# A change to a kernel

A Trainium2 kernel in raw Bass. Each change is traced through the code before it is run; then its result is given, and at the end why.

## The inputs

From the reference program:

~~~python
D_MODEL = 1024
BATCH = 1
SEQ = 256
DEPTH = 2
D_POOL = D_MODEL // 2
POOL_WINDOWS = (2, 4, 8, 16)
N_POOL_GROUPS = len(POOL_WINDOWS)
POOL_GROUP = D_POOL // N_POOL_GROUPS
D_ATTN = D_MODEL // 2
HEAD_DIM = 64
N_HEADS = D_ATTN // HEAD_DIM
DILATED_PATTERNS = ((128, 1), (512, 4), (2048, 16))
Q_BLOCK = 128
D_IN = D_POOL + 3 * D_ATTN
D_FF = 2816
N_EXPERTS = 8
TOP_K = 2
D_FF_EXPERT = 3584
EPS = 1e-6
N_DENSE = (DEPTH + 1) // 2
N_MOE = DEPTH // 2
D_MIX = D_MODEL
N_HEADS_A = 4
N_HEADS_B = 4
N_HEADS_C = D_MIX // HEAD_DIM - N_HEADS_A - N_HEADS_B
ROPE_DIM = HEAD_DIM // 4
ROPE_THETA = 500000.0
MOBA_BLOCK = 256
MOBA_TOPK = 3
DSA_TOPK = 256
IDX_HEADS = 8
IDX_DIM = 64
N_MOD = 9
RMS_EPS = 1e-6
NEG = -1e30
D_IN_2 = sum(SPLIT_SIZES)
_drawn_inputs = setup_inputs
def setup_inputs(seed=0):
    out = dict(first_inputs(seed))
    for name, value in second_inputs(seed + 1).items():
        if name != "x":
            out[name + "_2"] = value
    return out
def setup_inputs(seed=0):
    import zlib
    import numpy as np
    out = dict(_drawn_inputs(seed))
    spreads = {}
    factors = {'b_ada_2': 2.671, 'norm_g_2': 2.771, 'qk_g_2': 8.0, 'out_g_2': 4.263}
    for name, (base, spread) in spreads.items():
        noise = np.random.default_rng([zlib.crc32(name.encode()), seed]).standard_normal(out[name].shape)
        drawn = base * np.exp(spread * noise) if base else spread * noise
        out[name] = __import__('jax').numpy.asarray(drawn.astype(out[name].dtype))
    for name, factor in factors.items():
        out[name] = (out[name] * factor).astype(out[name].dtype)
    return out
~~~

## The kernel

This version passes the check below. Parts that the changes do not touch are left out, as marked.

~~~python
from contextlib import ExitStack
import concourse.bass as bass
import numpy as np
from concourse import mybir
P = 128
T = 256
D = 1024
KB = D // P
TT = T // P
D_FF = 2816
D_FFX = 3584
NE = 8
IDX = 8
NS = 4
TILE = 3072
FB = TILE // KB // P
COLS = FB * P
HD = 64
# ... lines 19 to 28 left out
IN1_F, IN1_V = 4, (256, 256)
# ... lines 30 to 35 left out
QKV_DST = (4, 5, 8, 9, None, None, None, None, 6, 7, 10, 11)
F_ORDER = (8, 9, 10, 11, 12, 0, 1, 2, 3, 4, 5, 6, 7, 13, 17, 14, 18, 15, 19, 16, 20)
# ... lines 38 to 41 left out
FX = D_FFX // P
# ... lines 43 to 50 left out
FFN_STAGE = (2, 5, 6, 9, 10, 13)
MOE_STAGE = 5
HEADS = {0: 0, 1: 2, 2: 3, 5: 6, 6: 7, 7: 9, 8: 10, 9: 11, 10: 13}
HEAD_AT = {n: i for i, n in enumerate(HEADS)}
# ... lines 55 to 61 stand in the diff
SPLIT_INPUTS = ["n0", "c0", "n1", "n2", "c1", "n5", "n6", "c2", "n7", "n8", "n9", "c3", "n10"]
Y_STAGE = (1, 2, 4, 5, 6, 8, 9, 10, 12, 13)
CONST = {}
_at = 0
for _n, _w in (("ident", P), ("headmean", P), ("rot", P), ("after", P),
# ... lines 67 to 80 left out
def build(nc, x_in, wstream, astream, crow, wpool, wrouter, vectors, consts, out):
# ... lines 82 to 87 left out
    with ctx:
        def sb(name, shape, dtype=fp32):
            return ctx.enter_context(nc.sbuf_tensor(name, shape, dtype))
        def sem(name):
            return ctx.enter_context(nc.semaphore(name))
# ... lines 93 to 95 left out
        xT = sb("xT", [P, KB, T])
        hT = sb("hT", [P, KB, T])
        cat = hT
        a_parts = sb("a_parts", [P, 2, KB, T], fp32r)
        a_hi, a_lo = a_parts[:, 0], a_parts[:, 1]
        sq = sb("sq", [P, KB, T])
        proj = sb("proj", [P, 21, T])
# ... lines 103 to 105 left out
        vtok = sb("vtok", [P, TT, 1032])
# ... lines 107 to 110 left out
        st_l = two_heads(proj[:, 8:11, :].rearrange("p k t -> p (k t)"), 0), two_heads(spare, 0)
        sm2 = (sm, sq[:, 4:8, :])
        pT = sb("pT", [P, 4, TT, P])
        small = sb("small", [P, 64])
        rope_t = branch[:, 0:4 * T].rearrange("p (i b t) -> p i b t", i=2, b=2)
        o_sq = sq[:, 0:2, :], proj[:, 6:8, :]
# ... lines 117 to 122 stand in the diff
                st_d[:, 0, 1])
        st_a = two_heads(sm[:, :, :].rearrange("p k t -> p (k t)"), 0), two_heads(spare, 3 * T)
        norm_s = pT[:, 0:2, :, :].rearrange("p a k t -> p a (k t)")
        sg, hid = sm[:, 0:2, :], sm[:, 2:4, :]
        hid_hi = sb("hid_hi", [P, 2, T], fp32r)
        hid_lo = sb("hid_lo", [P, 2, T], fp32r)
        ytok = proj[:, 0:2 * NE, :].rearrange("p (t j k) c -> p t j (k c)", t=TT, j=2)
        diag, gate = proj[:, 2 * NE, :], proj[:, 2 * NE + 1, :]
# ... lines 131 to 157 left out
        ones = sb("ones", [P, P])
# ... lines 159 to 162 left out
        def C(name):
            a, w = CONST[name]
            return cst[:, a:a + w]
        def V(name, i=0, n=None):
            a, w = VEC[name]
            return vec[:, a + i:a + i + (n or 1)]
        ps = ctx.enter_context(nc.psum_tensor("ps", [P, 8, 512], fp32))
        Y = ps[:, 0:4, :].rearrange("p b (h t) -> p (b h) t", h=2)
        SS = ps[:, 6, :]
# ... lines 172 to 176 left out
        hi_ready = sem("hi_ready")
        split_ready = sem("split_ready")
        split_used = sem("split_used")
        ah_ready = sem("ah_ready")
        as_ready = sem("as_ready")
# ... lines 182 to 189 left out
        x_ready = sem("x_ready")
# ... lines 191 to 201 left out
        head_hi = sem("head_hi")
        head_lo = sem("head_lo")
        y_done = sem("y_done")
        norm_root = sem("norm_root")
        normed = sem("normed")
        h_ready = sem("h_ready")
# ... lines 208 to 212 left out
        in_ready = sem("in_ready")
        in_copied = sem("in_copied")
# ... lines 215 to 222 left out
        pt_ready = sem("pt_ready")
        pt_copied = sem("pt_copied")
# ... lines 225 to 287 left out
        qsq_ready = sem("qsq_ready")
        qss_ready = sem("qss_ready")
# ... lines 290 to 295 stand in the diff
        rope_ready = sem("rope_ready")
        il_ready = sem("il_ready")
# ... lines 298 to 325 left out
        UP = 2 * KB * P
# ... lines 327 to 332 left out
        UNITS_BEFORE = [0]
# ... lines 334 to 340 left out
        for tiles in IN_TILES:
            units = []
            for i, (kind, j) in enumerate(tiles):
                n = FB if kind == "f" else TT
                units += [(i, kind, FB * j + b if kind == "f" else (j, b), b == n - 1) for b in range(n)]
# ... lines 346 to 352 stand in the diff
                return UNITS_BEFORE[m] + n - 1
            return max(UNITS_BEFORE[m] + n - 3, 1)
        def tile_half(stage, i, h):
            w = 2 * D if stage in IN_STAGE[:2] and i >= IN1_F else TILE
            return h * w // 2, (h + 1) * w // 2
# ... lines 358 to 370 left out
        def wait_unit(engine, m, u):
            i, last = unit_tile(m, u)
            if last:
                engine.wait_ge(split_used, i + 1)
            else:
                engine.wait_ge(in_ready, not_last[m, u])
# ... lines 377 to 388 left out
        def index_bank(i):
            return 4 + i % 4
# ... lines 391 to 402 stand in the diff
        done = 0
        for stage in Y_STAGE:
            if stage == MOE_STAGE:
                continue
            for k in range(KB):
                last = k == KB - 1 or (stage not in FFN_STAGE and k % FB == FB - 1)
# ... lines 409 to 413 left out
        def _(sp):
# ... lines 415 to 425 left out
            def load(i, up, down):
                s = i % NS
                if up:
                    sp.dma_start(ring[:, s, 0:UP], tile(i, 0, UP)).then_inc(tile_in[s], 16)
                if down:
                    sp.dma_start(ring[:, s, UP:TILE], tile(i, UP, TILE)).then_inc(down_in[s], 16)
            def up_free(i):
# ... lines 433 to 435 left out
                elif stage in FFN_STAGE:
                    sp.wait_ge(split_ready, 2 * SPLITS[stage] + up_part(i - STARTS[stage]) + 1)
# ... lines 438 to 440 left out
            sp.dma_start(xT[:, :, :], x_in).then_inc(x_loaded, 16)
            for i in range(2):
                load(i, True, True)
            for dst, src in ((cst[:, :], consts), (wp[:, :, :], wpool), (wr[:, :, :], wrouter)):
                sp.dma_start(dst, src).then_inc(consts_loaded, 16)
# ... lines 446 to 457 left out
            for a, b in ((0, 6), (6, KB)):
                sp.wait_ge(x_ready, KB * 10 + b)
                sp.dma_start(out[:, a:b, :], xT[:, a:b, :]).then_inc(stored, 16)
            sp.wait_ge(stored, 32)
        @block.gpsimd
        def _(pool):
            nc.gpsimd.memset(ones[:, :], 1.0).then_inc(const_set, 1)
            nc.gpsimd.memset(win[0][:, :, 0:16], 0.0).then_inc(const_set, 1)
            nc.gpsimd.memset(win[1][:, :, 0:16], 0.0).then_inc(const_set, 1)
            nc.gpsimd.memset(upad[:, :, 0:16], 0.0).then_inc(const_set, 1)
# ... lines 468 to 470 left out
            def norm(n):
                if n == 5:
                    pool.sem_inc(pair_ready, 3)
                for i in range(0 if n == 5 else 3):
                    pool.wait_ge(sq_ready, KB * norm_at(n) + 2 * i + 2)
                    nc.gpsimd.tensor_tensor(sq[:, 2 * i, :], sq[:, 2 * i, :], sq[:, 2 * i + 1, :], ALU.add)\
                        .then_inc(pair_ready, 1)
# ... lines 478 to 490 left out
            def windows(m):
# ... lines 492 to 495 left out
                for i, step in enumerate((1, 2, 4, 8)):
                    dst = win[i % 2]
# ... lines 498 to 542 left out
            pool.wait_ge(as_ready, KB * (SPLIT_INPUTS.index("c0") + 1))
# ... lines 544 to 554 left out
            pool.wait_ge(x_ready, KB * 4)
# ... lines 556 to 564 left out
            pool.wait_ge(as_ready, KB * (SPLIT_INPUTS.index("c2") + 1))
# ... lines 566 to 576 left out
        def _(act):
# ... lines 578 to 580 left out
            def head(n, half, unused=True):
                stage, at = HEADS[n], head_part(n, half)
                q = SPLITS[stage]
                act.wait_ge(tile_in[STARTS[stage] % NS], 16 * (STARTS[stage] // NS + 1))
                if at.stop > UP:
                    act.wait_ge(down_in[STARTS[stage] % NS], 16 * (STARTS[stage] // NS + 1))
                if q >= 2 and unused:
                    act.wait_ge(split_used, q - 1)
                nc.scalar.activation(w_hi[:, q % 2, at], ring[:, STARTS[stage] % NS, at], ACT.Copy)\
                    .then_inc(head_hi, 1)
            def inverse_root(dst, log, squares, eps, scale=1.0):
                after(act, "act", nc.scalar.activation(log, squares, ACT.Ln, scale=scale, bias=eps))
# ... lines 593 to 598 stand in the diff
                    head(n, 0)
                    head(n, 1)
                if n == 5:
                    act.wait_ge(both_roots, 1)
# ... lines 603 to 608 stand in the diff
                if early and HEADS[n] not in FFN_STAGE:
# ... lines 610 to 631 stand in the diff
                        if k == 0:
                            act.wait_ge(mod_done, MOD_BATCH[n])
                        shift = mod[:, (n - 5) // 3, 3 * ((n - 5) % 3) * KB + k:
                                    3 * ((n - 5) % 3) * KB + k + 1]
                        nc.scalar.activation(a_hi[:, k, :], sq[:, k, :], ACT.Identity, bias=shift)\
                            .then_inc(ah_ready, 1)
                        if n == 5:
                            nc.scalar.activation(hT[:, k, :], xT[:, k, :], ACT.Square).then_inc(final_sq, 1)
                if n in HEADS:
# ... lines 641 to 647 stand in the diff
                r, q = (STARTS[stage] + 1) % NS, (SPLITS[stage] + 1) % 2
                act.wait_ge(split_used, SPLITS[stage])
                act.wait_ge(tile_in[r], 16 * ((STARTS[stage] + 1) // NS + 1))
                return nc.scalar.activation(w_hi[:, q, at], ring[:, r, at], ACT.Copy)
            def split_input(name, src, ready, before):
                for k in range(KB):
                    act.wait_ge(ready, before + k + 1)
                    nc.scalar.activation(a_hi[:, k, :], src[:, k, :], ACT.Copy).then_inc(ah_ready, 1)
            def hi(stage, i, a, b):
# ... lines 657 to 660 left out
                nc.scalar.activation(w_hi[:, q % 2, a:b], ring[:, (STARTS[stage] + i) % NS, a:b], ACT.Copy)\
                    .then_inc(hi_ready, 1)
            def hi_tile(stage, i):
                if i < STREAM[stage]:
                    for h in range(2):
                        hi_half(stage, i, h)
            def hi_half(stage, i, h):
# ... lines 668 to 670 left out
                hi(stage, i, *tile_half(stage, i, h))
            def hi_outproj(stage):
                for i in range(2, OUTP):
                    hi_tile(stage, i)
            def in_copies(m, first=0, end=None):
# ... lines 676 to 695 stand in the diff
            def key_squares(m):
                act.wait_ge(in_copied, UNITS_BEFORE[m] + 15)
                nc.scalar.activation(hT[:, :, :], proj[:, 0:8, :], ACT.Square)\
                    .then_inc(qsq_ready, 1)
            def key_root(m):
                for g in range(2):
                    dst = hT[:, 4 * g:4 * g + 4, :]
                    act.wait_ge(qss_ready, 2 * (m - 2) + g + 1)
                    inverse_root(dst, dst, ps[:, 4 + 2 * g:6 + 2 * g, :].rearrange("p b (h t) -> p (b h) t", h=2),
                                 V("eps")).then_inc(root_ready, 1)
# ... lines 706 to 729 left out
            def copy_turned(u):
                act.wait_ge(pt_ready, u + 1)
                if u >= 8:
                    tt = u % 2
                    act.wait_ge(o_ready, u)
                    dst = pT[:, :, 0:tt + 1, :]
                    src = ps[:, 6:8, :].rearrange("p b (h k t) -> p (b h) k t", h=2, k=TT)[:, :, 0:tt + 1, :]
                elif u % 2 == 0:
                    dst = pT[:, :, u % 4 // 2, :]
                    src = ps[:, 2:4, :].rearrange("p b (h k t) -> p (b h) k t", h=2, k=TT)[:, :, 0, :]
                else:
                    dst = proj[:, 0:4, :].rearrange("p (a b) t -> p a b t", a=2) if u % 4 == 1 else \
                        proj[:, 4:12, :].rearrange("p (a b) t -> p a b t", a=2)[:, :, 0:2, :]
                    src = ps[:, 2:4, :].rearrange("p a (b t) -> p a b t", b=2)
                nc.scalar.activation(dst, src, ACT.Copy).then_inc(pt_copied, 1)
# ... lines 745 to 748 left out
            def pooled(m):
                for j in range(2):
                    act.wait_ge(z_ready, 2 * m + j + 1)
                    nc.scalar.activation(cat[:, 2 * j:2 * j + 2, :],
                                         ps[:, 6 + j, :].rearrange("p (b t) -> p b t", b=2),
                                         ACT.Copy).then_inc(z_copied, 1)
                act.wait_ge(z_copied, 2 * (m + 1))
                nc.scalar.activation(sq[:, 0:4, :], cat[:, 0:4, :], ACT.Square).then_inc(csq_ready, 1)
            def first_root(m):
                act.wait_ge(css_ready, 2 * m + 1)
                inverse_root(proj[:, 14, :], proj[:, 14, :], SS[:, 0:T], V("eps"), 1.0 / 512).then_inc(cat_root, 1)
            def second_root(m):
                act.wait_ge(css_ready, 2 * m + 2)
                inverse_root(proj[:, 15, :], proj[:, 15, :], ps[:, 7, 0:T], V("eps"), 1.0 / 512).then_inc(cat_root, 1)
            def o_root(m, j):
                dst = o_root_of(j)
# ... lines 765 to 767 left out
            def cat_hi(m, part):
                for k in part:
                    act.wait_ge(cat_ready, KB * m + k + 1)
                    nc.scalar.activation(a_hi[:, k, :], cat[:, k, :], ACT.Copy).then_inc(ah_ready, 1)
# ... lines 772 to 775 left out
            def mixer1(m):
# ... lines 777 to 779 left out
                in_copies(m, 0, 5)
                exps(u)
# ... lines 782 to 787 stand in the diff
                in_copies(m, 10, 13)
                pooled(m)
# ... lines 790 to 818 left out
            def stick_exp(m, pair):
# ... lines 820 to 823 left out
                nc.scalar.activation(st_a[pair % 2], st_z[pair], ACT.Exp, scale=-1.0).then_inc(a_exp, 1)
            def copy_sticks(m, pair):
                act.wait_ge(co_ready, 4 * (m - 2) + pair + 1)
                nc.scalar.activation(sq[:, 4 + pair, :], weigh_bank(pair), ACT.Square).then_inc(co_squares, 1)
                nc.scalar.activation(cat[:, 4 + pair, :], weigh_bank(pair), ACT.Copy).then_inc(co_copied, 1)
# ... lines 829 to 955 left out
            def moe_fast():
                def expert(n_e, r, last=False):
                    for c in range(FX):
# ... lines 959 to 970 left out
                        nc.scalar.activation(hid_hi[:, n % 2, 0:w], ps[:, 6, 0:w], ACT.Copy).then_inc(xhid_hi, 1)
# ... lines 972 to 1000 left out
                        if n_e == 0 and c == TURN + 1:
                            act.wait_ge(gp_ready, 1)
                            nc.scalar.activation(scatter[0:CAP, :], ps[0:CAP, 7, 0:T], ACT.Copy).then_inc(gp_copied, 1)
# ... lines 1004 to 1009 left out
                nc.scalar.activation(ye[0:CAP, 0:512], ps[0:CAP, 2 * ((NE - 1) % 2), :], ACT.Copy).then_inc(ye_ready, 1)
# ... lines 1011 to 1027 left out
            for i in range(4):
                act.wait_ge(ht_ready, i + 1)
                nc.scalar.activation(htok[:, i // 2, (i % 2) * 512:(i % 2 + 1) * 512], ps[:, 4 + i % 2, :],
                                     ACT.Copy).then_inc(ht_copied, 1)
# ... lines 1032 to 1035 left out
            for l in range(2):
# ... lines 1037 to 1040 left out
                norm(7 + 3 * l)
                ffn(3 + 2 * l, FF)
        @block.vector
        def _(dve):
            dve.wait_ge(x_loaded, 16 * 2)
            dve.wait_ge(const_set, 4)
# ... lines 1047 to 1053 stand in the diff
                if n >= 5:
                    s_at = lambda k: 3 * ((n - 5) % 3) * KB + k
                    e = SPLIT_INPUTS.index(f"n{n}")
                elif n < 3:
                    e = SPLIT_INPUTS.index(f"n{n}")
# ... lines 1059 to 1065 stand in the diff
                    dve.wait_ge(second_hi, SECOND_AT[n] + 1)
# ... lines 1067 to 1075 stand in the diff
                        nc.vector.scalar_tensor_tensor(hT[:, k, :], xT[:, k, :], g, norm_s[:, 1, :],
                                                       ALU.mult, ALU.mult).then_inc(h_ready, 1)
                    else:
                        by = both[:, 2 * KB + k:2 * KB + k + 1] if n == 5 else gs[:, n - 5, k:k + 1]
                        nc.vector.scalar_tensor_tensor(sq[:, k, :], xT[:, k, :], by, norm_s[:, 1, :],
                                                       ALU.mult, ALU.mult).then_inc(normed, 1)
                def rest(k):
                    dve.wait_ge(ah_ready, KB * e + k + 1)
                    if n >= 5:
                        dve.wait_ge(normed, KB * (n - 5) + k + 1)
                        at = s_at(k)
                        nc.vector.scalar_tensor_tensor(
# ... lines 1088 to 1097 stand in the diff
                    scaled(0)
# ... lines 1099 to 1110 stand in the diff
                    else:
# ... lines 1112 to 1117 stand in the diff
                nc.vector.tensor_tensor(w_lo[:, q, a:b], ring[:, (STARTS[stage] + i) % NS, a:b],
                                        w_hi[:, q, a:b], ALU.subtract).then_inc(split_ready, 1)
                if free:
                    dve.wait_ge(split_ready, n + 1)
                    dve.sem_inc(tile_used, 1)
            def lo_tiles(stage, tiles):
# ... lines 1124 to 1131 stand in the diff
                    last, count = Y_COUNT[Y_STAGE[r], k | 1]
                    dve.wait_ge(split_used if last else y_done, count)
                    if gate is None:
                        ins = nc.vector.tensor_tensor(xT[:, k, :], xT[:, k, :], Y[:, k, :], ALU.add)
                    else:
                        ins = nc.vector.scalar_tensor_tensor(xT[:, k, :], Y[:, k, :],
# ... lines 1138 to 1143 stand in the diff
                s_ps = ps[:, bank:bank + 2, :].rearrange("p b (h t) -> p (b h) t", h=2)[:, :, 0:nk]
                dve.wait_ge(s_ready, u + 1)
                if u >= 2:
# ... lines 1147 to 1170 left out
            def cat_rest(m, p):
                k = p
                dve.wait_ge(ah_ready, KB * SPLIT_INPUTS.index(f"c{m}") + p + 1)
                dve.wait_ge(cat_ready, KB * m + p + 1)
                nc.vector.tensor_tensor(a_lo[:, k, :], cat[:, k, :], a_hi[:, k, :],
                                        ALU.subtract).then_inc(as_ready, 1)
            def cat_norm(m):
# ... lines 1178 to 1185 left out
                lo_tiles(IN_STAGE[m] + 1, range(2, OUTP))
            def lo_outproj(m, j, h):
                stage = IN_STAGE[m] + 1
                lo(stage, j, h * TILE // 2, (h + 1) * TILE // 2, 2 * (SPLITS[stage] + j) + h, h == 1)
            def mixer1(m):
# ... lines 1191 to 1204 stand in the diff
                lo_outproj(m, 0, 0)
                dve.wait_ge(cat_root, 2 * m + 1)
                for p in range(first):
# ... lines 1208 to 1215 left out
            def mixer2(m):
                l = m - 2
                tiles = STREAM[IN_STAGE[m]]
                def qk_scaled(blocks):
                    for b in blocks:
                        dve.wait_ge(root_ready, 2 * l + b // 4 + 1)
                        nc.vector.scalar_tensor_tensor(proj[:, b, :], proj[:, b, :],
                                                       qkg[:, 4 * l + b // 2:4 * l + b // 2 + 1],
                                                       hT[:, b, :], ALU.mult, ALU.mult).then_inc(qk_ready, 1)
# ... lines 1225 to 1260 left out
                def barred(pair):
# ... lines 1262 to 1267 left out
                    nc.vector.tensor_tensor(st_z[pair], stick_banks(pair),
                                            C("barred").unsqueeze(1).broadcast_to([P, 2, T + P]),
                                            ALU.subtract).then_inc(zm_ready, 1)
# ... lines 1271 to 1278 left out
                def beta(pair):
                    n = 4 * l + pair
                    dve.wait_ge(sp_ready, n + 1)
                    nc.vector.tensor_tensor(st_z[pair], st_kept[pair], st_z[pair], ALU.subtract).then_inc(beta_ready, 1)
# ... lines 1283 to 1671 left out
            def modulation(g):
# ... lines 1673 to 1676 left out
                for n in ((0,), (1, 2), (3,), (4, 5))[g]:
                    l, j = divmod(n, 3)
                    scale = mod[:, l, (3 * j + 1) * KB:(3 * j + 2) * KB]
# ... lines 1680 to 1683 left out
                if g == 0:
                    for i in range(0, 8):
                        nc.vector.tensor_scalar(qkg[:, i:i + 1], V("qk_g", i),
                                                HD ** -0.5 if i % 2 == 0 else 1.0, None, ALU.mult)\
                            .then_inc(mod_step, 1)
                dve.wait_ge(mod_step, 8 + 2 * (1, 3, 4, 6)[g])
                dve.sem_inc(mod_done, 1)
            norm(0)
            mixer1(0)
# ... lines 1693 to 1699 stand in the diff
            residual(2)
            norm(3)
            router()
            moe()
            for l in range(2):
                norm(5 + 3 * l)
                ffn(2 + 2 * l, FF)
                if l == 0:
                    dve.wait_ge(x_ready, KB * 5)
# ... lines 1709 to 1716 left out
        def _(pe):
            mm = nc.tensor.matmul
# ... lines 1719 to 1722 left out
            def mm3(o, stationary, moving, start, stop):
                mm(o, stationary[0], moving[0], start=start, stop=False, skip_group_check=True)
                mm(o, stationary[0], moving[1], start=False, stop=False, skip_group_check=True)
                return mm(o, stationary[1], moving[0], start=False, stop=stop, skip_group_check=True)
            def parts(stage, i, a, b):
                q = (SPLITS[stage] + i) % 2
                return w_hi[:, q, a:b], w_lo[:, q, a:b]
            def wait_half(stage, i, k):
                if k % (KB // 2) == 0:
                    pe.wait_ge(split_ready, 2 * (SPLITS[stage] + i) + k // (KB // 2) + 1)
            def wait_input(name, k):
                pe.wait_ge(as_ready, KB * SPLIT_INPUTS.index(name) + k + 1)
            def norm(n):
                blocks = range(KB) if n == 5 else (0, 2, 6, 4, 7)
                for k in blocks:
                    if k < 6 and n != 5:
                        pe.wait_ge(pair_ready, 3 * norm_at(n) + k // 2 + 1)
                    else:
# ... lines 1741 to 1749 stand in the diff
                    ins = mm(ps[:, FINAL_BANK, 0:T], ones[:, :], hT[:, 2 * i, :], start=i == 0, stop=i == KB // 2 - 1)
                ins.then_inc(final_ss, 1)
# ... lines 1752 to 1771 stand in the diff
                for n, (i, kind, at, last) in enumerate(UNITS[m // 2]):
                    if i:
                        bank = unit_bank(m, n)
                        pe.wait_ge(in_copied, bank_free(m, n))
                        b = (at - FB * (at // FB)) if kind == "f" else at[1]
# ... lines 1777 to 1794 left out
            def between_units1(m, n):
                u = 4 * m
                if n == 4:
# ... lines 1798 to 1803 stand in the diff
                    turned(u, 0)
                if n == 9:
                    pe.wait_ge(pt_copied, u + 1)
                    turned(u + 1, 1)
                if n == 12:
# ... lines 1809 to 1814 left out
                    pe.wait_ge(in_copied, UNITS_BEFORE[m] + 12)
# ... lines 1816 to 1823 left out
            def between_units(m, n):
# ... lines 1825 to 1833 left out
                for j in ROPE_JOBS.get(n, ()):
# ... lines 1835 to 1840 left out
                    else:
                        pe.wait_ge(in_copied, before + b - 8 + w)
# ... lines 1843 to 1846 left out
                for i in INDEX_JOBS.get(n, ()):
# ... lines 1848 to 1854 left out
                    mm(ps[:, index_bank(i), 0:P * (tt + 1)], proj[r:r + HD, 8 + j // 2, tt * P:(tt + 1) * P],
                       proj[r:r + HD, 12, 0:P * (tt + 1)], start=True, stop=True).then_inc(il_ready, 1)
# ... lines 1857 to 1866 left out
                if n == 23:
                    pe.wait_ge(in_copied, before + 19)
# ... lines 1869 to 1936 left out
            def scores(u, tt, qb, kb):
                nk, bank = P * (tt + 1), 0 if u < 8 else 4
# ... lines 1939 to 1954 left out
            def values(u, tt, v0):
# ... lines 1956 to 1960 left out
                bank = 4 + u % 2 if u < 8 else 3
# ... lines 1962 to 2061 left out
            def ffn(f, n, norm_n):
                base, stage = chunks_before(f), FFN_STAGE[f]
                q0 = SPLITS[stage]
                def up(c, r=0):
# ... lines 2066 to 2069 left out
                    for k, g in [(k, g) for k in range(KB) for g in range(2)] if c < 2 else \
# ... lines 2071 to 2078 left out
                        hi, lo = parts(stage, c, at, at + P)
                        bank = gu_bank(c) + g
# ... lines 2081 to 2188 left out
            def moe_fast():
# ... lines 2190 to 2192 left out
                    nc.tensor.transpose(ps[:, 6, 0:CAP], hid[0:CAP, n % 2, 0:P], C("ident")[0:CAP, 0:CAP]).then_inc(xturn_ready, 1)
# ... lines 2194 to 2212 left out
                def down(n, r):
                    b, c, bank = n % 2, n % FX, 2 * (n // FX % 2)
# ... lines 2215 to 2244 left out
                def expert(n_e, r, last=False):
                    for c in range(FX):
# ... lines 2247 to 2254 left out
                        for half in range(2):
                            if last and c == TURN_BACK[half]:
                                pe.wait_ge(mixed_ready, TT)
# ... lines 2258 to 2269 left out
                        if n_e == 0 and c == TURN:
                            pe.wait_ge(gplace_ready, TT)
# ... lines 2272 to 2276 left out
                pe.sem_inc(xdown_done, 2)
                pe.sem_inc(xturn_ready, 2)
# ... lines 2279 to 2286 left out
            def moe():
                pe.wait_ge(place_ready, TT)
                gather(0, 6)
                pe.wait_ge(wide_ready, 1)
                gather(1, 7)
                is_wide = nc.tensor.value_load(wide[0:1, 0:1], min_val=0, max_val=1)
                with nc.tensor.If(is_wide == 0):
# ... lines 2294 to 2304 stand in the diff
            moe()
            for l in range(2):
                norm(5 + 3 * l)
                ffn(2 + 2 * l, FF, 5 + 3 * l)
                norm(6 + 3 * l)
# ... lines 2310 to 2327 left out
def _constants():
    c = np.zeros((P, N_CONST), np.float32)
    def put(name, a):
        at, w = CONST[name]
# ... lines 2332 to 2343 left out
    for tt in range(TT):
# ... lines 2345 to 2356 left out
    cos, sin = np.ones((P, T), np.float32), np.zeros((P, T), np.float32)
# ... lines 2358 to 2373 left out
    at = 0
# ... lines 2375 to 2427 left out
~~~

## The check

Each version is built for the chip and then run in the instruction-level simulator with its race detector on. The run must end, and the outputs must be finite and agree with the reference within bounds. A version can fail by a data race, a semaphore race, a deadlock, NaN or inf, wrong values, a read of memory that it has not written, or a refusal by the build. The simulator fills memory that was never written with NaN and refuses most reads of bytes that still belong to an earlier tile.

## Change 1, to the kernel above

~~~diff
--- before.py
+++ after.py
@@ -55,7 +55,7 @@
 SECOND_AT = {n: i for i, n in enumerate(n for n in HEADS if HEADS[n] in FFN_STAGE)}
 CAT_FIRST = 4
 FINAL_AT = 8
-WARM = 24
+WARM = 30
 FINAL_BANK = 3
 NORM_AFTER = {0: 2, 2: 6, 3: 8, 4: 9}
 SPLITS = [STARTS[i] - (STREAM[MOE_STAGE] if i > MOE_STAGE else 0) for i in range(len(STREAM) + 1)]
@@ -117,6 +117,8 @@
         relu_l = branch[:, 4 * T:12 * T].rearrange("p (b t) -> p b t", b=8)
         select = (sb("select0", [P, P]), sq[:, 3, :])
         top8 = sb("top8", [P, 8])
+        root_of = sb("root_of", [P, TT])
+        root_row = sb("root_row", [P, T])
         st_d = branch[:, 0:4 * 2 * (T + P)].rearrange("p (b i h t) -> p b i h t", b=2, i=2, h=2)
         st_kept = st_d[:, 0, 0], st_d[:, 1, 0], st_d[:, 0, 0], st_d[:, 1, 0]
         st_z = (st_d[:, 0, 1], st_d[:, 1, 1], two_heads(pT[:, :, :, :].rearrange("p a t c -> p (a t c)"), 0),
@@ -290,6 +292,8 @@
         qk_ready = sem("qk_ready")
         rot_ready = sem("rot_ready")
         root_ready = sem("root_ready")
+        token_roots = sem("token_roots")
+        by_token = sem("by_token")
         o_sums = sem("o_sums")
         o_rooted = sem("o_rooted")
         cos_ready = sem("cos_ready")
@@ -346,7 +350,7 @@
             UNITS.append(units)
         def unit_bank(m, n):
             if m < 2:
-                return n if n < 4 else 4 + n % 2
+                return (4, 5, 7, 0)[n] if n < 4 else 4 + n % 2
             return n % 4 if m < 2 or n < 19 else n % 2
         def bank_free(m, n):
             if n >= (4 if m < 2 else 19):
@@ -391,12 +395,20 @@
         def head_part(n, half):
             if HEADS[n] in FFN_STAGE:
                 return slice(half * D, (half + 1) * D)
-            cut = UP if n else TILE // 2
-            return slice(half * cut, cut + half * (TILE - cut))
+            if n == 0:
+                return slice(half * D, (half + 1) * D)
+            return slice(half * UP, UP + half * (TILE - UP))
+        def heads_before(n):
+            return 2 * HEAD_AT[n] + (n > 0)
+        RAW = (0, 2)
+        def h_before(n):
+            return KB * (n // 2)
         def norm_at(n):
             return n - (n > 4)
         def head_half(n, k):
-            if HEADS[n] not in FFN_STAGE and n:
+            if n == 0:
+                return {0: 0, D // COLS: 1, UP // COLS: 2}.get(k)
+            if HEADS[n] not in FFN_STAGE:
                 return {0: 0, UP // COLS: 1}.get(k)
             return {0: 0, KB // 2: 1}.get(k)
         Y_COUNT = {}
@@ -593,6 +605,8 @@
                 return nc.scalar.activation(dst, log, ACT.Exp, scale=-0.5)
             def norm(n):
                 early = n in NORM_AFTER.values()
+                def opened():
+                    act.sem_inc(hi_ready, 1 if HEADS[n] in FFN_STAGE else 2)
                 if n in (2, 5, 6, 8, 9):
                     nc.scalar.preload_act_table_set("natural_log_exp_and_others")
                 if n in HEADS and n and not early:
@@ -603,6 +617,11 @@
                 for k in range(KB):
                     if n:
                         act.wait_ge(x_ready, KB * (n - 1 - (n == 5)) + k + 1)
+                    if n in RAW:
+                        nc.scalar.activation(a_hi[:, k, :], xT[:, k, :], ACT.Identity,
+                                             scale=V("norm_mix", (n // 2) * KB + k)).then_inc(ah_ready, 1)
+                        if n == 0 and k in (1, 3, 5):
+                            head(0, k // 2)
                     nc.scalar.activation(sq[:, k, :], xT[:, k, :], ACT.Square,
                                          scale=both[:, KB + k:KB + k + 1] if n == 5 else D ** -0.5)\
                         .then_inc(sq_ready, 1)
@@ -610,22 +629,21 @@
                     head(n, 1)
                 if n in SECOND_AT:
                     second(n, 0).then_inc(second_hi, 1)
-                if n == 0:
-                    head(n, 0)
+                if n in RAW:
+                    opened()
+                    hi_tile(HEADS[n], 1)
                 act.wait_ge(ss_ready, norm_at(n) + 1)
-                inverse_root(norm_s[:, 1, :], norm_s[:, 0, :], SS[:, 0:T],
+                inverse_root(root_row[:, :] if n in RAW else norm_s[:, 1, :], norm_s[:, 0, :], SS[:, 0:T],
                              both[:, 3 * KB:3 * KB + 1] if n == 5 else V("eps")).then_inc(norm_root, 1)
                 if n == 3:
                     act.wait_ge(both_squares, 1)
                     after(act, "act", nc.scalar.activation(both[:, KB:2 * KB], both[:, 0:KB], ACT.Ln))
                     nc.scalar.activation(both[:, KB:2 * KB], both[:, KB:2 * KB], ACT.Exp, scale=0.5)\
                         .then_inc(both_roots, 1)
-                if n in HEADS:
-                    if n == 0:
-                        head(n, 1)
-                    act.sem_inc(hi_ready, 1 if HEADS[n] in FFN_STAGE else 2)
-                if n < 3:
-                    split_input(f"n{n}", hT, h_ready, KB * n)
+                if n in HEADS and n not in RAW:
+                    opened()
+                if n == 1:
+                    split_input("n1", hT, h_ready, h_before(1))
                 elif n >= 5:
                     for k in range(KB):
                         act.wait_ge(normed, KB * (n - 5) + k + 1)
@@ -641,7 +659,7 @@
                     stage = HEADS[n]
                     if stage in FFN_STAGE:
                         second(n, 1).then_inc(hi_ready, 1)
-                    else:
+                    elif n not in RAW:
                         hi_tile(stage, 1)
             def second(n, half):
                 stage, at = HEADS[n], slice(half * D, (half + 1) * D)
@@ -676,20 +694,23 @@
                 stage = IN_STAGE[m]
                 for n, (i, kind, at, last) in list(enumerate(UNITS[m // 2]))[first:end]:
                     bank = unit_bank(m, n)
-                    wait_unit(act, m, n)
+                    if m >= 2 or kind == "v":
+                        wait_unit(act, m, n)
                     if kind == "v":
                         cols, (v, tt) = IN_COLS[m // 2], at
                         a, b = sum(cols[:v]), sum(cols[:v + 1])
-                        nc.scalar.activation(vtok[:, tt, a:b], ps[:, bank, 0:b - a], ACT.Copy)\
+                        if m < 2:
+                            act.wait_ge(in_copied, UNITS_BEFORE[m] + IN1_F * FB)
+                            act.wait_ge(by_token, m + 1)
+                            nc.scalar.activation(vtok[:, tt, a:b], ps[:, bank, 0:b - a], ACT.Identity,
+                                                 scale=root_of[:, tt:tt + 1]).then_inc(in_copied, 1)
+                        else:
+                            nc.scalar.activation(vtok[:, tt, a:b], ps[:, bank, 0:b - a], ACT.Copy)\
+                                .then_inc(in_copied, 1)
+                    elif m >= 2:
+                        nc.scalar.activation(proj[:, F_ORDER[at], :], ps[:, bank, 0:T], ACT.Copy,
+                                             scale=HD ** -0.5 if 13 <= F_ORDER[at] < 17 else 1.0)\
                             .then_inc(in_copied, 1)
-                    else:
-                        if m < 2 and 4 <= at < 8:
-                            dst, scale = upad[:, at - 4, 16:16 + T], 1.0
-                        else:
-                            isq = at in (0, 1, 8, 9) if m < 2 else (13 <= F_ORDER[at] < 17)
-                            dst = proj[:, QKV_DST[at] if m < 2 else F_ORDER[at], :]
-                            scale = HD ** -0.5 if isq else 1.0
-                        nc.scalar.activation(dst, ps[:, bank, 0:T], ACT.Copy, scale=scale).then_inc(in_copied, 1)
                     if last:
                         if i + 2 < STREAM[stage]:
                             hi_tile(stage, i + 2)
@@ -782,6 +803,8 @@
                 in_copies(m, 5, 6)
                 exps(u + 1)
                 in_copies(m, 6, 8)
+                act.wait_ge(token_roots, m + 1)
+                nc.scalar.activation(root_of[:, :], ps[:, 7, 0:TT], ACT.Copy).then_inc(by_token, 1)
                 copy_turned(u)
                 in_copies(m, 8, 10)
                 copy_turned(u + 1)
@@ -1047,7 +1070,7 @@
             def head(n, half):
                 at = head_part(n, half)
                 r, q = STARTS[HEADS[n]] % NS, SPLITS[HEADS[n]] % 2
-                dve.wait_ge(head_hi, 2 * HEAD_AT[n] + half + 1)
+                dve.wait_ge(head_hi, heads_before(n) + half + 1)
                 nc.vector.tensor_tensor(w_lo[:, q, at], ring[:, r, at], w_hi[:, q, at], ALU.subtract)\
                     .then_inc(head_lo, 1)
             def norm(n):
@@ -1059,7 +1082,7 @@
                 if n == 5:
                     head(n, 0)
                     head(n, 1)
-                if n in (2, 6, 9):
+                if n in (6, 9):
                     head(n, 1)
                 if n in SECOND_AT:
                     stage = HEADS[n]
@@ -1067,9 +1090,8 @@
                     q = (SPLITS[stage] + 1) % 2
                     nc.vector.tensor_tensor(w_lo[:, q, 0:D], ring[:, (STARTS[stage] + 1) % NS, 0:D],
                                             w_hi[:, q, 0:D], ALU.subtract).then_inc(second_lo, 1)
-                if n == 0:
-                    head(0, 0)
-                dve.wait_ge(norm_root, norm_at(n) + 1)
+                if n not in RAW:
+                    dve.wait_ge(norm_root, norm_at(n) + 1)
                 def scaled(k):
                     if n < 4:
                         g = V("norm_ffn" if n % 2 else "norm_mix", (n // 2) * KB + k)
@@ -1088,10 +1110,17 @@
                             a_lo[:, k, :], sq[:, k, :], mod[:, (n - 5) // 3, at:at + 1], a_hi[:, k, :],
                             ALU.add, ALU.subtract).then_inc(as_ready, 1)
                     else:
-                        dve.wait_ge(h_ready, KB * n + k + 1)
+                        dve.wait_ge(h_ready, h_before(n) + k + 1)
                         nc.vector.tensor_tensor(a_lo[:, k, :], hT[:, k, :], a_hi[:, k, :],
                                                 ALU.subtract).then_inc(as_ready, 1)
-                if n == 3:
+                if n == 0:
+                    for k in range(KB):
+                        raw_rest(n, k)
+                        if k in (1, 3, 5):
+                            head(0, k // 2)
+                elif n == 2:
+                    head(2, 1)
+                elif n == 3:
                     for k in range(KB):
                         scaled(k)
                 else:
@@ -1099,12 +1128,10 @@
                     for k in range(1, KB):
                         scaled(k)
                         rest(k - 1)
-                        if n == 0 and k == 4:
-                            head(0, 1)
                     rest(KB - 1)
                 if n in HEADS:
                     stage = HEADS[n]
-                    dve.wait_ge(head_lo, 2 * HEAD_AT[n] + 2)
+                    dve.wait_ge(head_lo, heads_before(n) + (3 if n == 0 else 2))
                     if stage in FFN_STAGE:
                         dve.sem_inc(split_ready, 1)
                         lo(stage, 1, D, UP, 2 * SPLITS[stage] + 1, False)
@@ -1112,6 +1139,12 @@
                         dve.sem_inc(split_ready, 2)
                         dve.sem_inc(tile_used, 1)
                         lo_tiles(stage, [1])
+            def raw_rest(n, k):
+                dve.wait_ge(ah_ready, KB * SPLIT_INPUTS.index(f"n{n}") + k + 1)
+                if n:
+                    dve.wait_ge(x_ready, KB * (n - 1) + k + 1)
+                nc.vector.scalar_tensor_tensor(a_lo[:, k, :], xT[:, k, :], V("norm_mix", (n // 2) * KB + k),
+                                               a_hi[:, k, :], ALU.mult, ALU.subtract).then_inc(as_ready, 1)
             def lo(stage, i, a, b, n, free):
                 dve.wait_ge(hi_ready, n + 1)
                 q = (SPLITS[stage] + i) % 2
@@ -1124,8 +1157,10 @@
                 for i in tiles:
                     for h in range(2):
                         lo(stage, i, *tile_half(stage, i, h), 2 * (SPLITS[stage] + i) + h, h == 1)
-            def residual(r, gate=None, early=None):
+            def residual(r, gate=None, early=None, raw=None):
                 for k in range(KB):
+                    if raw and k >= 2:
+                        raw_rest(raw, k - 2)
                     if early and k == 6:
                         head(early, 0)
                         head(early, 1)
@@ -1138,6 +1173,8 @@
                                                              hg[:, gate, k:k + 1], xT[:, k, :],
                                                              ALU.mult, ALU.add)
                     ins.then_inc(x_ready, 1)
+                for k in (KB - 2, KB - 1) if raw else ():
+                    raw_rest(raw, k)
             def masked(u, mask):
                 nk, buf, at = P * (u % 2 + 1), sm2[u % 2], 16 * (u % 2)
                 bank = 0 if u < 8 else 4
@@ -1191,14 +1228,40 @@
                 u, stage = 4 * m, IN_STAGE[m]
                 first = CAT_FIRST
                 masks = [C(f"lmult{i}") for i in range(2)]
-                lo_tiles(stage, [2])
+                def lo_part(i, h):
+                    lo(stage, i, *tile_half(stage, i, h), 2 * (SPLITS[stage] + i) + h, h == 1)
+                def scaled_unit(n):
+                    wait_unit(dve, m, n)
+                    if 4 <= n < 8:
+                        dst, scale = upad[:, n - 4, 16:16 + T], 1.0
+                    else:
+                        dst, scale = proj[:, QKV_DST[n], :], HD ** -0.5 if n in (0, 1, 8, 9) else 1.0
+                    nc.vector.scalar_tensor_tensor(dst, ps[:, unit_bank(m, n), 0:T], scale, root_row[:, :],
+                                                   ALU.mult, ALU.mult).then_inc(in_copied, 1)
+                dve.wait_ge(norm_root, norm_at(2 * m) + 1)
+                for n in range(3):
+                    scaled_unit(n)
+                lo_part(2, 0)
+                scaled_unit(3)
+                lo_part(2, 1)
+                scaled_unit(4)
                 dve.wait_ge(consts_loaded, 16 * 3)
                 masked(u, masks[0])
+                scaled_unit(5)
                 divided(u)
                 masked(u + 1, masks[1])
-                lo_tiles(stage, [3])
+                scaled_unit(6)
+                lo_part(3, 0)
+                scaled_unit(7)
+                lo_part(3, 1)
                 divided(u + 1)
-                lo_tiles(stage, [4, 5])
+                scaled_unit(8)
+                lo_part(4, 0)
+                scaled_unit(9)
+                lo_part(4, 1)
+                scaled_unit(10)
+                scaled_unit(11)
+                lo_tiles(stage, [5])
                 masked(u + 2, masks[0])
                 divided(u + 2)
                 masked(u + 3, masks[1])
@@ -1693,7 +1756,7 @@
             residual(0, early=1)
             norm(1)
             ffn(0, FF)
-            residual(1)
+            residual(1, raw=2)
             norm(2)
             both_norms()
             mixer1(1)
@@ -1741,9 +1804,9 @@
                         pe.wait_ge(sq_ready, KB * norm_at(n) + k + 1)
                     ins = mm(SS[:, 0:T], ones[:, :], sq[:, k, :], start=k == 0, stop=k == KB - 1)
                 ins.then_inc(ss_ready, 1)
-                if n in HEADS:
+                if n in HEADS and n not in RAW:
                     for _ in range(6):
-                        mm(ps[:, 7, 0:T], ones[:, :], xT[:, 0, :] if n == 0 else C("cos"), start=True, stop=True)
+                        mm(ps[:, 7, 0:T], ones[:, :], C("cos"), start=True, stop=True)
             def final_sum():
                 for i in range(KB // 2):
                     pe.wait_ge(final_pairs, i + 1)
@@ -1752,20 +1815,22 @@
             def wait_head(n, k):
                 half = head_half(n, k)
                 if half is not None:
-                    pe.wait_ge(head_lo, 2 * HEAD_AT[n] + half + 1)
+                    pe.wait_ge(head_lo, heads_before(n) + half + 1)
                 wait_input(f"n{n}", k)
             def wait_h(n, k):
-                pe.wait_ge(h_ready, KB * n + k + 1)
+                pe.wait_ge(h_ready, h_before(n) + k + 1)
             def inproj(m, n):
                 u = UNITS_BEFORE[m]
                 stage = IN_STAGE[m]
                 if u:
                     pe.wait_ge(in_copied, u)
                 for k in range(KB):
+                    if n in RAW and k == KB - 1:
+                        norm(n)
                     wait_head(n, k)
                     for b in range(FB):
                         at = k * COLS + b * P
-                        ins = mm3(ps[:, b, 0:T], parts(stage, 0, at, at + P),
+                        ins = mm3(ps[:, unit_bank(m, b), 0:T], parts(stage, 0, at, at + P),
                                   (a_hi[:, k, :], a_lo[:, k, :]), k == 0, k == KB - 1)
                         if k == KB - 1:
                             ins.then_inc(split_used if b == FB - 1 else in_ready, 1)
@@ -1798,6 +1863,11 @@
                     pe.wait_ge(consts_loaded, 16 * 3)
                     pe.wait_ge(in_copied, UNITS_BEFORE[m] + 4)
                     scores(u, 0, 4, 8)
+                    pe.wait_ge(norm_root, norm_at(2 * m) + 1)
+                    for tt in range(TT):
+                        ins = mm(ps[:, 7, tt:tt + 1], root_row[:, tt * P:(tt + 1) * P], C("ident")[:, 0:1],
+                                 start=True, stop=True)
+                    ins.then_inc(token_roots, 1)
                 if n == 5:
                     scores(u + 1, 1, 4, 8)
                 if n == 7:
@@ -2294,11 +2364,9 @@
                     moe_fast()
                 with nc.tensor.Else():
                     moe_wide()
-            norm(0)
             mixer1(0, 0)
             norm(1)
             ffn(0, FF, 1)
-            norm(2)
             mixer1(1, 2)
             norm(3)
             router()
~~~

### Trace

**Step 1. Hunks in order.**
- `WARM` goes from 24 to 30.
- New SBUF `root_of` [P,2] and `root_row` [P,256]; new semaphores `token_roots` and `by_token`.
- `unit_bank` for m<2 gives units 0 to 3 banks 4, 5, 7, 0.
- Head 0 is cut in three; `heads_before`, `h_before` and `RAW` are added; `head_half` changes.
- ACT `norm`: for n 0 and 2, `a_hi` = x·g directly, `opened()` and tile 1 come early, and the root goes to `root_row`.
- ACT `in_copies`, for m<2: feature units are no longer copied; value units are scaled by `root_of`. `mixer1` copies bank 7 into `root_of`.
- DVE: head counts, `raw_rest`, `residual(raw=)`, and `scaled_unit` interleaved with `lo_part`.
- PE: `norm` moves inside `inproj` at k=7, dummy matmuls are dropped for RAW, and at n==4 the root is turned into bank 7.

**Step 2. Do the three head pieces match their consumers?** COLS=384. Pieces are [0,1024), [1024,2048), [2048,3072). `head_half` gives k=2 (columns 768 to 1151) piece 1 and k=5 (1920 to 2303) piece 2. Blocks k=0,1 end at 768 and k=4 ends at 1920, so each wait comes in time. The last piece has `at.stop > UP`, so ACT also waits for `down_in`.

**Step 3. Head counters.** Norm 0 gives three increments. `heads_before(1)` = 2+1 = 3 and `heads_before(2)` = 5, so `head(2,1)` waits for 7 = 3+2+2. DVE waits `head_lo` for 3 at n=0 and heads_before+2 elsewhere. `wait_head` uses the same function. Any hidden user of the old formula is not printed.

**Step 4. `h_ready`.** Only norms 1 and 3 now increment it among n<5. `h_before(1)`=0 and `h_before(3)`=8, agreeing with `split_input("n1", ...)`, `rest` and `wait_h`.

**Step 5. Does norm 0 deadlock?** The ACT loop waits on nothing from PE. It gives `a_hi` k, heads at k=1,3,5, and all `sq_ready`. DVE runs `raw_rest` 0 and 1, then head 0, which needs `head_hi` 1, issued at ACT's k=1. PE consumes k=0 to 6, then runs `norm(0)` needing `pair_ready` and `sq_ready` 8, which do not depend on PE. ACT's `opened()` gives `hi_ready` 2 and `hi_tile(0,1)` gives 4; tile 1 is loaded at the start. DVE's `lo_tiles(stage,[1])` needs 3 and 4. The chain ends.

**Step 6. Norm 2 against residual 1.** DVE at k=2 calls `raw_rest(2,0)`, waiting `ah_ready` 8·3+1=25. ACT needs `x_ready` 8+1, given at residual k=0. The last trips, k=6,7, are in the trailing loop after their `x_ready`. Are `a_hi` and `a_lo` still read by ffn 0? The residual waits `y_done` or `split_used` on late down matmuls, and the Trainium skill (TensorE) says MATMULs complete in program order, so the up matmuls have finished. `sem_inc(hi_ready, 2)` now precedes the `ss_ready` wait; stage 2 halves were already consumed, because all `x_ready` of residual 1 were waited for.

**Step 7. Banks at `inproj`.** Three groups are open in banks 4, 5, 7 while SS accumulates in bank 6. No bank is shared, so one group's start does not clear another. For m=1, DVE reads Y in banks 0 to 3 while PE writes 4, 5, 7, so these are disjoint. Removing the bank 7 dummies for RAW matters, since unit 2 is held there. Unit 3 enters bank 0 only after all eight `a_lo` blocks of tile 0, hence after residual 1 read Y.

**Step 8. Reuse.** Unit 4 (bank 4) waits `in_copied` U+3, so units 0 to 2 have been read. Unit 5 waits U+4; unit 6 (bank 4) waits U+5, covering unit 4; unit 11 waits U+10, covering unit 9. At n==4, PE waits U+4 before `scores` in bank 0, covering unit 3. The turning matmul into bank 7 follows, with unit 2 already read.

**Step 9. The turned root.** Stationary `root_row[:, tt*P:...]`, moving `ident[:,0:1]`: output row p is root_row[0, tt·128+p], the token's root. All operands are fp32 SBUF tiles and both run over partitions 0 to 127. PE waits `norm_root` 1 for m=0 and 3 for m=1; norms 0, 1, 2 give three. The second start clears bits, not the first column's data, as the Trainium skill (PSUM) states. `consts_loaded` 48 is waited above it.

**Step 10. Who orders ACT's read of bank 7 against the pooling result there?** PE's wait U+12 counts only DVE increments. ACT, however, issues the `root_of` copy before `copy_turned(u)`, and PE at n==9 waits `pt_copied` u+1. The Trainium skill (TensorE) calls ScalarE's queue strict FIFO, so that increment follows the read. The pooling matmul is in hidden lines; `in_copies(m, 10, 13)` before `pooled(m)` suggests it is past n=9.

**Step 11. Interleaving in `mixer1`.** DVE units 0 to 2 need tile 0 and `norm_root`. `lo_part(2,0)` needs ACT's tile 2, issued at unit 2 in `in_copies(m,0,5)`. ACT no longer waits on the unit; the slot's reuse wait would be in hidden lines of `hi_half`, which the outproj and later tiles call as well. Unit 5 needs `in_copied` U+4, given before `masked(u)`. `masked(u+1)` needs PE n==5. Unit 6 needs tile 2, done. `lo_part(3,0)` needs ACT after `exps(u)`, which needs `masked(u)`, done. `lo_part(4,0)` needs ACT past `copy_turned(u)`, hence PE's n==7 turn, after `divided(u)`, and tile 2's `split_used` at unit 8, which waits U+7 (unit 6 scaled). Unit 10 sits behind n==9's turn of u+1, after `divided(u+1)`, already issued. `lo_tiles(stage,[5])` follows unit 11. ACT's `in_copies(m,10,13)` waits U+12, given by then. No cycle is found.

**Step 12. Increment order on `in_copied`.** DVE gives units 0 to 11; ACT waits U+12 before its own four, and PE waits for U=16 before m=1. The two engines' increments do not mix.

**Step 13. Values.** Features get scale·root, q also HD^-0.5, upad 1.0; v tokens get `root_of[:, tt:tt+1]`, with `by_token` m+1 waited. Norm gain stays in x·g, and both halves of the split use the same product. `scalar_tensor_tensor` has one PSUM tensor input and one SBUF, which is legal. ACT reads V(norm_mix) early; its starting wait is not printed, but x and vectors share `x_loaded`, whose safe value is 32. Growth of 1032 bytes is small.

**Step 14. Weighing.** No printed line gives a failure. The riskiest new access is ACT's read of bank 7 before pooling reuses it, closed by `pe.wait_ge(pt_copied, u + 1)`. The residual doubt lies in `hi_half`'s hidden wait and hidden counter users. The forecast is a pass.

Verdict before the run: it passes the check (chance of passing: 79 in 100).

### Result

The version passed the check. It also gave the right result on a Trainium2 chip.

## Why change 1 passed

A near version failed with a data race:

~~~text
RaceCondition: Single-core race (core 0)
WRITE(pT) without proper synchronization with prior op READ(pT) which is DVE instruction #30, but this WRITE is only synchronized with DVE instructions through #27.
Prior Instruction I-9343 : DVE TensorScalarPtr wait:S[in_ready]>=6 out=[dt.float32@branch_set+832:[[3264, 128], [1, 256]]] in=[dt.float32@ps_set+2560:[[4096, 128], [1, 256]], 1, dt.float32@pT_set+256:[[1024, 128], [1, 256]]] op0=AluOpType.mult reverse0=False op1=AluOpType.mult reverse1=False apply_transpose=False is_tensor_scalar_addr=False is_scalar_tensor_tensor=True is_tensor_tensor_scan=False negate_second_output=False  update:S[in_copied]++1
[cut]
~~~

From that version to this one (the hunks that bear on the fault; 2 others are left out):

~~~diff
--- before.py
+++ after.py
@@ -119,4 +119,5 @@
         top8 = sb("top8", [P, 8])
         root_of = sb("root_of", [P, TT])
+        root_row = sb("root_row", [P, T])
         st_d = branch[:, 0:4 * 2 * (T + P)].rearrange("p (b i h t) -> p b i h t", b=2, i=2, h=2)
         st_kept = st_d[:, 0, 0], st_d[:, 1, 0], st_d[:, 0, 0], st_d[:, 1, 0]
@@ -633,5 +634,5 @@
                     hi_tile(HEADS[n], 1)
                 act.wait_ge(ss_ready, norm_at(n) + 1)
-                inverse_root(norm_s[:, 1, :], norm_s[:, 0, :], SS[:, 0:T],
+                inverse_root(root_row[:, :] if n in RAW else norm_s[:, 1, :], norm_s[:, 0, :], SS[:, 0:T],
                              both[:, 3 * KB:3 * KB + 1] if n == 5 else V("eps")).then_inc(norm_root, 1)
                 if n == 3:
@@ -1236,5 +1237,5 @@
                     else:
                         dst, scale = proj[:, QKV_DST[n], :], HD ** -0.5 if n in (0, 1, 8, 9) else 1.0
-                    nc.vector.scalar_tensor_tensor(dst, ps[:, unit_bank(m, n), 0:T], scale, norm_s[:, 1, :],
+                    nc.vector.scalar_tensor_tensor(dst, ps[:, unit_bank(m, n), 0:T], scale, root_row[:, :],
                                                    ALU.mult, ALU.mult).then_inc(in_copied, 1)
                 dve.wait_ge(norm_root, norm_at(2 * m) + 1)
@@ -1865,5 +1866,5 @@
                     pe.wait_ge(norm_root, norm_at(2 * m) + 1)
                     for tt in range(TT):
-                        ins = mm(ps[:, 7, tt:tt + 1], norm_s[:, 1, tt * P:(tt + 1) * P], C("ident")[:, 0:1],
+                        ins = mm(ps[:, 7, tt:tt + 1], root_row[:, tt * P:(tt + 1) * P], C("ident")[:, 0:1],
                                  start=True, stop=True)
                     ins.then_inc(token_roots, 1)
~~~

The place that could most easily have broken is where the root is kept while `scaled_unit` still needs it. `norm_s` is a view of `pT`: `norm_s[:, 1, :]` covers elements 256 to 511. In the near version the DVE units read the root there.

The message names that read. Output `branch_set+832` fits `upad[:, 3, 16:16 + T]` (16 + 3·272), and `in_ready>=6` fits unit 7. Its third operand is `pT_set+256`.

The write is not named. Likely it is ACT's `copy_turned(u)`: for u = 0 it fills `pT[:, :, 0, :]`, which includes elements 256 to 383. PE calls `turned(u, 0)` once the weights of `divided(u)` exist, and DVE issues unit 7 later. So the chain reaching the write cannot cover that read, as "only synchronized with DVE instructions through #27" against read #30 says.

Here `inverse_root(root_row[:, :] if n in RAW else norm_s[:, 1, :], ...)` puts the root in its own tensor, and `scaled_unit` and the turning matmul read it there. The next write of `root_row` is in `norm(2)`, after `ss_ready`. PE reaches that sum only past its wait for 16 `in_copied`, after every unit of m = 0 was scaled. The deciding rule, that a write must be ordered after earlier reads of its bytes, comes from the message.

The trace in hindsight. The forecast was right, but the trace did not reach the risk that the near run exposes. Step 1 lists `root_row` as new, and step 9 checks its layout and `norm_root` count. No step notes that `norm_s` lies in `pT`, which `copy_turned` overwrites while units 6 to 11 may still have to be scaled, or asks who orders the rewrite of `root_row` in `norm(2)`. Step 12's 16 `in_copied` before m = 1 supplies that order unused. Step 14 calls the bank 7 read riskiest.

Step 10 infers the pooling position, step 11 leaves the reuse wait in `hi_half` open, and step 13 assumes ACT's starting wait. The pass settles these for the simulated run.

To carry over. When a change delays the use of a value past later phases, look up which buffer its name is a view of, and check that every later writer of those bytes waits for the last delayed read.
